# A change to a kernel

A Trainium2 kernel in Tile for eight cores. Each change is traced through the code before it is run; then its result is given, and at the end why.

## The inputs

From the reference program:

~~~python
D_MODEL = 1024
BATCH = 1
SEQ = 512
DEPTH = 2
D_MIX = D_MODEL
A_WIDTH = D_MIX // 2
B_WIDTH = D_MIX - A_WIDTH
A_HEADS = 4
A_HEAD_DIM = A_WIDTH // A_HEADS
CHUNK = 128
B_HEADS = 4
B_VAL_DIM = B_WIDTH // B_HEADS
B_KEY_DIM = B_VAL_DIM // 2
QK_WIDTH = B_HEADS * B_KEY_DIM
GATE_RANK = 16
GATE_NORMALIZER = 16.0
N_IN = 2 * A_WIDTH + 2 * QK_WIDTH + 2 * B_WIDTH + 2 * GATE_RANK
D_FF = 2816
CONV_WIDTH = 3
EPS = 1e-6
kernel_name = "hybrid_gmlp_gla_convffn_encoder"
_drawn_inputs = setup_float32
def setup_float32(seed: int = 0) -> dict:
    key = jax.random.key(0)
    ks = jax.random.split(key, 20)
    f32 = jnp.float32
    nrm = lambda k, shape, scale: jax.random.normal(k, shape, f32) * scale
    return {
        "x": nrm(ks[0], (BATCH, SEQ, D_MODEL), 1.0),
        "g_mix": 1.0 + nrm(ks[1], (DEPTH, D_MODEL), 0.02),
        "w_in": nrm(ks[2], (DEPTH, D_MODEL, N_IN), D_MODEL ** -0.5),
        "w_s": nrm(ks[3], (DEPTH, A_HEADS, CHUNK, CHUNK), CHUNK ** -0.5),
        "b_s": 1.0 + nrm(ks[4], (DEPTH, A_HEADS, CHUNK), 0.1),
        "ln_g": 1.0 + nrm(ks[5], (DEPTH, A_HEADS, A_HEAD_DIM), 0.02),
        "ln_b": nrm(ks[6], (DEPTH, A_HEADS, A_HEAD_DIM), 0.02),
        "w_gate_f": nrm(ks[7], (DEPTH, GATE_RANK, QK_WIDTH), GATE_RANK ** -0.5),
        "b_gate_f": nrm(ks[8], (DEPTH, QK_WIDTH), 0.1),
        "w_gate_b": nrm(ks[9], (DEPTH, GATE_RANK, QK_WIDTH), GATE_RANK ** -0.5),
        "b_gate_b": nrm(ks[10], (DEPTH, QK_WIDTH), 0.1),
        "g_gla": 1.0 + nrm(ks[11], (DEPTH, B_HEADS, B_VAL_DIM), 0.02),
        "w_out": nrm(ks[12], (DEPTH, D_MIX, D_MODEL), D_MIX ** -0.5),
        "g_ffn": 1.0 + nrm(ks[13], (DEPTH, D_MODEL), 0.02),
        "w_up": nrm(ks[14], (DEPTH, D_MODEL, 2 * D_FF), D_MODEL ** -0.5),
        "conv_w": nrm(ks[15], (DEPTH, CONV_WIDTH, 2 * D_FF), CONV_WIDTH ** -0.5),
        "conv_b": nrm(ks[16], (DEPTH, 2 * D_FF), 0.02),
        "w_down": nrm(ks[17], (DEPTH, D_FF, D_MODEL), D_FF ** -0.5),
        "g_final": 1.0 + nrm(ks[18], (D_MODEL,), 0.02),
    }
def setup_float32(seed=0):
    import zlib
    import numpy as np
    out = dict(_drawn_inputs(seed))
    spreads = {}
    factors = {'ln_g': 4.7,
     'ln_b': 4.745,
     'b_gate_f': 3.6,
     'b_gate_b': 3.343,
     'g_gla': 5.315,
     'g_ffn': 2.988,
     'conv_b': 3.093,
     'g_final': 2.906}
    for name, (base, spread) in spreads.items():
        noise = np.random.default_rng([zlib.crc32(name.encode()), seed]).standard_normal(out[name].shape)
        drawn = base * np.exp(spread * noise) if base else spread * noise
        out[name] = __import__('jax').numpy.asarray(drawn.astype(out[name].dtype))
    for name, factor in factors.items():
        out[name] = (out[name] * factor).astype(out[name].dtype)
    return out
def setup_inputs():
    return {k: jnp.asarray(v).astype(jnp.bfloat16) for k, v in setup_float32(0).items()}
~~~

## The kernel

This version passes the check below. Parts that the changes do not touch are left out, as marked.

~~~python
import ml_dtypes
import numpy as np
import concourse.bass as bass
from concourse import mybir
S = 512
HW_TILES = ((0, 128), (128, 128), (256, 96))
D_FF = 2816
EPS = 1e-6
ALL8 = ("core_a", "core_b", "hbm")
HEAD = ("core_a", "core_b")
LNEXP = "natural_log_exp_and_others"
GELU = "gelu_and_others"
def input_shard_spec():
    return {
# ... lines 15 to 17 left out
        "g_final": (ALL8,),
# ... lines 19 to 22 left out
        "ln_g": (None, HEAD, None),
        "ln_b": (None, HEAD, None),
# ... lines 25 to 30 left out
def _tables():
    bf = ml_dtypes.bfloat16
    ident = np.eye(128, dtype=np.float32).astype(bf)
# ... lines 34 to 37 left out
    masks = np.concatenate([mf, mf, mb, mb], axis=1).astype(bf)
# ... lines 39 to 51 left out
    return ident, masks, tab.reshape(2, 128, 30)
def kernel(tc, ins, outs):
    nc = tc.nc
    bf = mybir.dt.bfloat16
    f32 = mybir.dt.float32
    i32 = mybir.dt.int32
    A = mybir.ActivationFunctionType
    O = mybir.AluOpType
    out = outs[0]
    PE, ACT, DVE, POOL, SP = nc.tensor, nc.scalar, nc.vector, nc.gpsimd, nc.sync
# ... lines 62 to 65 left out
    pid_sp = nc.sync.partition_id()
    pid_v = nc.vector.partition_id()
    half_sp = pid_sp % 2
    head_sp = pid_sp // 2
# ... lines 70 to 75 stand in the diff
        cst = es.enter_context(tc.sbuf_pool(name="cst", bufs=1))
        big = es.enter_context(tc.sbuf_pool(name="big", bufs=1))
        wk = es.enter_context(tc.sbuf_pool(name="wk", bufs=2))
        wk1 = es.enter_context(tc.sbuf_pool(name="wk1", bufs=1))
        psp = es.enter_context(tc.psum_pool(name="psp", bufs=8))
        def ps(name, dt=f32):
            if dt == f32:
                return psp.tile([128, 512], f32, name=name, tag="ps")
            return psp.tile([128, 1024], dt, name=name, tag="ps")
        E = mybir.EngineType
        es.enter_context(
            tc.manual_schedule(engines={E.PE, E.Activation, E.DVE, E.SP, E.Pool})
        )
        ACT.preload_act_table_set(LNEXP)
        wz = cst.tile([128, 512], bf, name="wz")
        DVE.memset(wz[:], 0.0)
        def warm(n):
            p = ps("warm")
            for _ in range(n):
                PE.matmul(p[:], wz[:, 0:128], wz[:], start=True, stop=True)
        warm(6)
        xin = cst.tile([128, 4, 128], bf, name="xin")
        SP.dma_start(out=xin[:], in_=ins["x"][0].rearrange("(n p) c -> p n c", p=128))
        vga = cst.tile([2, 128], bf, name="vga")
        ACT.dma_start(out=vga[:], in_=ins["g_mix"][:, :])
        ident = cst.tile([128, 128], bf, name="ident")
        SP.dma_start(out=ident[:], in_=ident_d[:, :])
        wkr, wq2, wv, wva, wu, wg = [], [], [], [], [], []
        wgate, wo, wupg, wupv, wdn = [], [], [], [], []
        for l in range(2):
            wkr.append(big.tile([128, 8, 96], bf, name=f"wkr{l}"))
            wq2.append(big.tile([128, 8, 128], bf, name=f"wq2{l}"))
            wva.append(big.tile([128, 8, 128], bf, name=f"wva{l}"))
            wv.append(big.tile([128, 8, 128], bf, name=f"wv{l}"))
            wu.append(big.tile([128, 8, 128], bf, name=f"wu{l}"))
            wg.append(big.tile([128, 8, 128], bf, name=f"wg{l}"))
            wo.append(big.tile([128, 2, 4, 128], bf, name=f"wo{l}"))
            wupg.append(big.tile([128, 8, 352], bf, name=f"wupg{l}"))
# ... lines 114 to 129 stand in the diff
                POOL.tensor_copy(ap, src)
        def load_gate(l, eng):
            eng.dma_start(out=wgate[l][64:80, 0:64], in_=ins["w_gate_f"][l])
            eng.dma_start(out=wgate[l][80:96, 64:128], in_=ins["w_gate_b"][l])
            eng.dma_start(out=wgate[l][97:98, 0:64], in_=ins["b_gate_f"][l][None, :])
            eng.dma_start(out=wgate[l][97:98, 64:128], in_=ins["b_gate_b"][l][None, :])
        def load_kr(l, src=None):
            after(wkr[l][0:1, 0, 0:1], src)
            SP.dma_start(out=wkr[l][:, :, 64:96], in_=win[l][:, :, 2560:2592])
            SP.dma_start(out=wkr[l][:, :, 0:64], in_=win[l][:, :, bass.ds(head_sp * 64 + 1280, 64)])
        def load_seg(t, l, off, src=None):
            after(t[0:1, 0, 0:1], src)
            SP.dma_start(out=t[:], in_=win[l][:, :, bass.ds(head_sp * 128 + off, 128)])
        def load_u(l, src=None):
            load_seg(wu[l], l, 0, src)
        def load_va(l, src=None):
            load_seg(wva[l], l, 512, src)
        def load_q(l, src=None):
            after(wq2[l][0:1, 0, 0:1], src)
            SP.dma_start(out=wq2[l][:, :, 0:64], in_=win[l][:, :, bass.ds(head_sp * 64 + 1024, 64)])
        def load_v(l, src=None):
            load_seg(wv[l], l, 1536, src)
        def load_g(l, src=None):
            load_seg(wg[l], l, 2048, src)
        def load_wo(l, src=None):
            after(wo[l][0:1, 0, 0, 0:1], src)
            SP.dma_start(
                out=wo[l][:], in_=ins["w_out"][l].rearrange("(a h p) c -> p a h c", a=2, h=4)
            )
        def load_up(l, src=None):
            w = ins["w_up"][l].rearrange("(k p) c -> p k c", p=128)
            after(wupg[l][0:1, 0, 0:1], src)
            SP.dma_start(out=wupg[l][:], in_=w[:, :, bass.ds(pid_sp * 352, 352)])
            SP.dma_start(out=wupv[l][:], in_=w[:, :, bass.ds(pid_sp * 352 + D_FF, 352)])
        def load_dn(l, src=None):
            d = ins["w_down"][l].rearrange("(r q) c -> q r c", r=8)
            after(wdn[l][0:1, 0, 0, 0:1], src)
# ... lines 167 to 173 stand in the diff
        DVE.memset(ones_e[:], 1.0 / 128)
        eps = cst.tile([128, 1], f32, name="eps")
        DVE.memset(eps[:], EPS)
        c8 = cst.tile([8, 128], bf, name="c8")
        DVE.memset(c8[:], 1.0 / 1024)
        sgn = cst.tile([128, 2], f32, name="sgn")
# ... lines 180 to 191 left out
        shared = (
            [t[:] for t in xg_all[:2] + ss_all + mix_all] + [t[:] for t in hid_all] + [fss_all[:]]
        )
        NSEM = 4 * 4 + 2 * 2 + 2 * 4 + 4
# ... lines 196 to 201 stand in the diff
            sem_i[0] += 1
            inc = cc.remote_dma_broadcast_einops(dst, src, repeat=pattern, remote_sem=sem)
            cc.wait_inc(sem, inc, acquire=[acquire])
        def rsqrt(dst, src, tmp):
            ACT.activation(tmp, src, A.Ln, bias=eps[0 : src.shape[0], :])
            ACT.activation(dst, tmp, A.Exp, scale=-0.5)
        def send_x(i, add):
            ssrs = []
            sqs = []
            for hf in range(2):
                xg = wk.tile([128, 256], bf, name="xg")
                x_new = add(hf, xg)
                bcast(xg_all[i][:, hf], xg[:], "R p f -> S p R f", xg_all[i][:, hf])
                sq = wk.tile([128, 256], bf, name="sq")
                ACT.activation(sq[:], x_new[:], A.Square)
                sqs.append(sq)
            warm(2)
            for hf in range(2):
                pss = ps("pss")
                PE.matmul(pss[0:1, 0:256], ones[:, 0:1], sqs[hf][:], start=True, stop=True)
# ... lines 222 to 224 left out
                warm(1 if hf == 0 else 3)
            return xg
        def add_into(xT, pxs, g):
            xTg = [wk1.tile([128, 256], f32, name=f"xTg{hf}") for hf in range(2)]
            xn = [wk.tile([128, 256], f32, name=f"xT{hf}") for hf in range(2)]
            for hf in range(2):
                POOL.tensor_scalar(xTg[hf][:], xT[hf][:], g, None, O.mult)
            def add(hf, xg):
                DVE.scalar_tensor_tensor(xg[:], pxs[hf][:, 0:256], g, xTg[hf][:], O.mult, O.add)
                DVE.tensor_tensor(xn[hf][:], pxs[hf][:, 0:256], xT[hf][:], O.add)
                return xn[hf]
            return xn, add
        def recv_rstd(i, hf, rstd):
            prs = ps("prs")
            PE.matmul(prs[:, 0:256], c8[:], ss_all[i][:, hf], start=True, stop=True)
            rln = wk.tile([128, 256], f32, name="rln")
            rsqrt(rstd[:, hf], prs[:, 0:256], rln[:])
        px0 = ps("xT0", bf)
        for n in range(4):
            PE.transpose(px0[:, n * 128 : (n + 1) * 128], xin[:, n, :], ident[:])
        pga = ps("vgaT", bf)
        PE.transpose(pga[:, 0:2], vga[:], ident[0:2, 0:2])
        cga = cst.tile([128, 2], f32, name="cga")
        DVE.tensor_copy(cga[:], pga[:, 0:2])
        xT = [wk.tile([128, 256], f32, name=f"xT{hf}") for hf in range(2)]
        def first(hf, xg):
            src = px0[:, hf * 256 : hf * 256 + 256]
            DVE.tensor_scalar(xg[:], src, cga[:, 0:1], None, O.mult)
            DVE.tensor_copy(xT[hf][:], src)
# ... lines 254 to 264 stand in the diff
        SP.dma_start(
            out=tab[:],
            in_=tab_d[bass.ds(half_sp, 1), :, :].rearrange("o p (t k) -> (o p) t k", t=5),
        )
        ws_raw = cst.tile([128, 2, 128], bf, name="ws_raw")
# ... lines 270 to 282 stand in the diff
            SP.dma_start(
                out=cw[l * 4 : l * 4 + 3],
                in_=ins["conv_w"][l].rearrange("t (g c) -> t g c", g=2)[:, :, bass.ds(off, 352)],
            )
            SP.dma_start(
                out=cw[l * 4 + 3 : l * 4 + 4],
                in_=ins["conv_b"][l : l + 1].rearrange("t (g c) -> t g c", g=2)[:, :, bass.ds(off, 352)],
# ... lines 290 to 325 stand in the diff
            for gv in range(2):
                for j, (o, n) in enumerate(HW_TILES):
                    PE.transpose(
                        p[0:n, (gv * 3 + j) * 8 : (gv * 3 + j) * 8 + 8], cw[:, gv, o : o + n], ident[0:8, 0:8]
                    )
            for gv in range(2):
                for lo, hi, n in ((0, 2, 128), (2, 3, 96)):
                    DVE.tensor_scalar(
# ... lines 334 to 337 left out
                        O.mult,
                    )
            for lo, hi, n in ((0, 2, 128), (2, 3, 96)):
                DVE.tensor_scalar(cgh[0:n, lo:hi, :], cwT[0:n, 0, lo:hi, 3:8:4], 0.5, None, O.mult)
        def gate_diag(l):
            t = wk1.tile([128, 3, 3, 128], bf, name="dg")
            for j, (o, n) in enumerate(HW_TILES):
                DVE.tensor_tensor(
                    t[0:n, j],
                    ident[0:n, :].unsqueeze(1).broadcast_to([n, 3, 128]),
                    cwT[0:n, 0, j, 4 * l : 4 * l + 3].unsqueeze(2).broadcast_to([n, 3, 128]),
                    O.mult,
                )
            return t
        for l in range(2):
            xa = xg_all[2 * l]
            pkr = ps("p_kr")
            rstd = wk1.tile([128, 2, 256], bf, name="rstd")
            rln2 = wk1.tile([128, 512], f32, name="rln2")
            for hf in range(2):
                for k in range(8):
                    PE.matmul(
                        pkr[0:96, hf * 256 : hf * 256 + 256],
                        wkr[l][:, k, :],
                        xa[:, hf, k, :],
                        start=k == 0,
# ... lines 364 to 369 stand in the diff
                    )
                    rsqrt(rstd[:].rearrange("p a f -> p (a f)"), prs[:], rln2[:])
            hT = [big.tile([128, 8, 256], bf, name=f"hT{hf}", tag=f"h{hf}") for hf in range(2)]
            def scale_h(eng, hf, off):
                for r in range(0, 8, 4):
                    eng.tensor_tensor(
                        hT[hf][:, r : r + 4, :],
                        xa[:, bass.ds(off, 1), r : r + 4, :].rearrange("p o r f -> p (o r) f"),
                        rstd[:, bass.ds(off, 1), :].broadcast_to([128, 4, 256]),
                        O.mult,
                    )
            def proj(p, w, m, hf):
                for k in range(8):
# ... lines 383 to 389 stand in the diff
            em = wk1.tile([128, 4, 128], f32, name="em")
            ep = wk1.tile([128, 2, 128], f32, name="ep")
            kb = wk1.tile([64, 512], bf, name="kb")
            pu = ps("p_u")
            u = wk1.tile([128, 256], bf, name="u")
            va = wk1.tile([128, 2, 128], f32, name="va")
            th = wk1.tile([128, 256], f32, name="th")
            vb = wk1.tile([128, 4, 128], bf, name="vb")
            kinv = wk1.tile([128, 4, 128], bf, name="kinv")
            qdec = wk1.tile([128, 2, 128], bf, name="qdec")
            qc = wk1.tile([128, 2, 3, 128], bf, name="qc")
            def kr(dst, lo, n, off):
                DVE.tensor_tensor(
                    dst,
                    pkr[lo : lo + n].rearrange("p (a n i) -> p a n i", a=2, n=2)[:, bass.ds(off, 1)].rearrange(
                        "p o n i -> p (o n) i"
                    ),
                    rstd[lo : lo + n]
                    .rearrange("p a (n i) -> p a n i", n=2)[:, bass.ds(off, 1)]
                    .rearrange("p o n i -> p (o n) i"),
                    O.mult,
                )
            pzs = [None, None]
            def gate_z(c):
                pzs[c] = ps("p_z")
                z = pzs[c][:, 0:260].rearrange("p (n i) -> p n i", n=2)
                PE.matmul(z[0:64], wgate[l][64:98, 0:64], rT[64:98, 2 * c : 2 * c + 2, 1:131], start=True, stop=True)
                PE.matmul(z[64:128], wgate[l][64:98, 64:128], rT[64:98, 2 * c : 2 * c + 2, 0:130], start=True, stop=True)
                a = ab[:, 2 * c : 2 * c + 2, :]
                ACT.activation(a, z, A.Abs)
                ACT.activation(a, a, A.Exp, scale=-1.0)
                ACT.activation(a, a, A.Ln, bias=1.0)
                DVE.scalar_tensor_tensor(la[:, 2 * c : 2 * c + 2, :], z, 0.0, a, O.min, O.subtract)
                DVE.tensor_tensor_scan(
                    pre[:, 2 * c : 2 * c + 2, :].rearrange("p n i -> p (n i)"),
                    reset[:].rearrange("p n i -> p (n i)"),
                    la[:, 2 * c : 2 * c + 2, :].rearrange("p n i -> p (n i)"),
                    0.0,
# ... lines 428 to 434 stand in the diff
                        PE.matmul(
                            pv[:, n * 128 : (n + 1) * 128],
                            hT[half][:, k, (n % 2) * 128 : (n % 2) * 128 + 128],
                            wv[l][:, k, :],
# ... lines 439 to 444 stand in the diff
            scale_h(POOL, 1, oth_p)
            for c, off in ((0, half_v), (1, oth_v)):
# ... lines 447 to 452 stand in the diff
                    PE.matmul(
                        pva[:, n * 128 : (n + 1) * 128],
                        hT[0][:, k, n * 128 : n * 128 + 128],
                        wva[l][:, k, :],
# ... lines 457 to 473 stand in the diff
                    pk[:, c * 256 : c * 256 + 256].rearrange("p (n i) -> p n i", n=2),
# ... lines 475 to 481 stand in the diff
                tab[:, 0:4, :].rearrange("p t k -> p k t"),
# ... lines 483 to 496 stand in the diff
            for c in range(2):
                POOL.tensor_tensor(
                    qc[:, c],
                    qdec[:, c, :].unsqueeze(1).broadcast_to([128, 3, 128]),
# ... lines 501 to 513 stand in the diff
                    PE.matmul(
                        psc[:, c * 128 : (c + 1) * 128],
                        kinv[d * 64 : d * 64 + 64, c, :],
                        qdec[d * 64 : d * 64 + 64, c, :],
# ... lines 518 to 537 stand in the diff
                others = [m for m in range(4) if m != c]
                PE.matmul(o_, vb[:, c, :], sc[:, c, :], start=True, stop=False)
# ... lines 540 to 594 stand in the diff
            DVE.scalar_tensor_tensor(sg[:], po[:, 0:256], ghalf[:, l : l + 1], sg[:], O.mult, O.mult)
            DVE.tensor_tensor(mxb[:], ro[:], sg[:], O.mult)
            bcast(mix_all[l][:, :, 1, :], mxb[:], "R p f -> S p R f", mix_all[l][:, :, 1, :])
# ... lines 598 to 606 stand in the diff
                            pxs[s][:, 0:256],
                            wo[l][:, ab_, h, :],
                            mix_all[l][:, 2 * h + s, ab_, :],
                            start=ab_ == 0 and h == 0,
                            stop=ab_ == 1 and h == 3,
                        )
            xT, add = add_into(xT, pxs, col[:, l : l + 1])
            mark = send_x(2 * l + 1, add)
            if l == 0:
                load_dn(0, mark[0:1, 0:1])
                load_kr(1)
                load_u(1)
                load_gate(1, SP)
            xf = xg_all[2 * l + 1]
            rstd = wk1.tile([128, 2, 256], bf, name="rstd")
            pz0 = [ps("p_upg"), ps("p_upv")]
            def up0(hf, gv):
                for k in range(8):
                    PE.matmul(
                        pz0[gv][:, hf * 256 : hf * 256 + 256],
                        (wupg, wupv)[gv][l][:, k, 0:128],
                        xf[:, hf, k, :],
                        start=k == 0,
# ... lines 630 to 636 stand in the diff
            )
# ... lines 638 to 643 stand in the diff
            def scale_h2(eng, hf, r):
                eng.tensor_tensor(
                    h2[hf][:, r : r + 4, :],
                    xf[:, hf, r : r + 4, :],
                    rstd[:, hf : hf + 1, :].broadcast_to([128, 4, 256]),
                    O.mult,
                )
            rstd_f = rstd[:].rearrange("p a f -> p (a f)")
# ... lines 652 to 665 stand in the diff
                            pz[gv][0:n, hf * 256 : hf * 256 + 256],
                            (wupg, wupv)[gv][l][:, k, o : o + n],
                            h2[hf][:, k, :],
# ... lines 669 to 675 stand in the diff
                ACT.activation(z1[0:n, a:b], src[0:n, a:b], A.Identity, scale=c_[:, 1:2], bias=c_[:, 3:4])
                lo, hi = max(a, 1), min(b, 511)
                DVE.scalar_tensor_tensor(
                    z1[0:n, lo:b], src[0:n, lo - 1 : b - 1], c_[:, 0:1], z1[0:n, lo:b], O.mult, O.add
                )
                DVE.scalar_tensor_tensor(
                    z1[0:n, a:hi], src[0:n, a + 1 : hi + 1], c_[:, 2:3], z1[0:n, a:hi], O.mult, O.add
                )
            def gate_conv(j, zg, pc, a, b):
                n = HW_TILES[j][1]
                lo, hi = max(a, 1), min(b, 511)
                PE.matmul(pc[0:n, a:b], dg[0:n, j, 1, 0:n], zg[0:n, a:b], start=True, stop=False)
                PE.matmul(pc[0:n, lo:b], dg[0:n, j, 0, 0:n], zg[0:n, lo - 1 : b - 1], start=False, stop=False)
                PE.matmul(pc[0:n, a:hi], dg[0:n, j, 2, 0:n], zg[0:n, a + 1 : hi + 1], start=False, stop=True)
            def act(j, pc, z1, a, b):
                n = HW_TILES[j][1]
                th2 = wk.tile([128, 512], f32, name="th2")
                ACT.activation(
                    th2[0:n, a:b], pc[0:n, a:b], A.Tanh, scale=0.5, bias=cgh[0:n, j, l : l + 1]
                )
                DVE.scalar_tensor_tensor(
                    z1[0:n, a:b], pc[0:n, a:b], cwT[0:n, 0, j, 4 * l + 3 : 4 * l + 4], z1[0:n, a:b], O.add, O.mult
                )
                hid = wk.tile([128, 512], bf, name=f"hid{a}")
                DVE.scalar_tensor_tensor(hid[0:n, a:b], th2[0:n, a:b], 1.0, z1[0:n, a:b], O.add, O.mult)
                dst = hid_all[2][0:n, a // 256] if j == 2 else hid_all[j][0:n]
                bcast(dst, hid[0:n, a:b], "R p f -> S p R f", dst)
                return hid
            def new_z():
                return wk.tile([128, 512], f32, name="z1")
            def copy_g(j, pz):
                n = HW_TILES[j][1]
# ... lines 708 to 750 stand in the diff
                        PE.matmul(
                            pfs[hf][:, 0:256],
                            wdn[l][0:n, j, r, :],
                            rhs,
# ... lines 755 to 761 stand in the diff
                load_g(1)
                load_wo(1)
                load_up(1)
# ... lines 765 to 768 left out
        for hf in range(2):
            xg = wk.tile([128, 256], bf, name="xg")
            x_new = add(hf, xg)
            sq = wk.tile([128, 256], bf, name="sq")
            ACT.activation(sq[:], x_new[:], A.Square)
            p = ps("finT", bf)
            for n in range(2):
                PE.transpose(p[:, n * 128 : (n + 1) * 128], xg[:, n * 128 : (n + 1) * 128], ident[:])
# ... lines 777 to 779 left out
            pss = ps("pss")
            for n in range(2):
                PE.matmul(pss[:, n : n + 1], sq[:, n * 128 : (n + 1) * 128], ones[:, 0:1], start=True, stop=True)
            DVE.tensor_copy(fss[hf][:], pss[:, 0:2])
            bcast(fss_all[:, hf], fss[hf][:], "R p n -> S p R n", fss_all[:, hf])
        for hf in range(2):
            tot = wk.tile([128, 2], f32, name="tot")
            DVE.tensor_reduce(tot[:], fss_all[:, hf].rearrange("p r n -> p n r"), mybir.AxisListType.X, O.add)
            fr = wk.tile([128, 2], f32, name="fr")
            ACT.activation(fr[:], tot[:], A.Ln, bias=eps[:], scale=1.0 / 1024)
            ACT.activation(fr[:], fr[:], A.Exp, scale=-0.5)
            for q in range(2):
                n = 2 * hf + q
                ot = (wupg, wupv)[hf][0][:].rearrange("p k c -> p (k c)")[:, q * 1024 : q * 1024 + 1024]
                src = fin_all[:, n].rearrange("p r c -> p (r c)")
                DVE.tensor_scalar(ot, src, fr[:, q : q + 1], None, O.mult)
                SP.dma_start(out=out[0, n * 128 : (n + 1) * 128, :], in_=ot)
~~~

## The check

Each version is built for the chip and then run in the instruction-level simulator with its race detector on. The run must end, and the outputs must be finite and agree with the reference within bounds. A version can fail by a data race, a semaphore race, a deadlock, NaN or inf, wrong values, a read of memory that it has not written, or a refusal by the build. The simulator fills memory that was never written with NaN and refuses most reads of bytes that still belong to an earlier tile. Tile gives a tile its slot at its first write; tiles of one tag take their slots in the order in which the code first writes them, while other ready work may be reordered; a deadlock over slots is found when the kernel is built.

## Change 1, to the kernel above

~~~diff
--- before.py
+++ after.py
@@ -70,6 +70,8 @@
     half_v = nc.vector.snap(pid_v % 2)
     oth_v = nc.vector.snap(1 - pid_v % 2)
     oth_p = nc.gpsimd.snap(1 - nc.gpsimd.partition_id() % 2)
+    half_p = nc.gpsimd.snap(nc.gpsimd.partition_id() % 2)
+    half_t = nc.tensor.snap(nc.tensor.partition_id() % 2)
     from contextlib import ExitStack
     es = ExitStack()
     with es:
@@ -114,16 +116,9 @@
             wupv.append(big.tile([128, 8, 352], bf, name=f"wupv{l}"))
             wdn.append(big.tile([128, 3, 8, 128], bf, name=f"wdn{l}"))
             t = big.tile([128, 128], bf, name=f"wgate{l}")
-            POOL.memset(t[64:128, :], 0.0)
-            POOL.memset(t[96:97, :], 30000.0)
             wgate.append(t)
         rT = cst.tile([128, 4, 132], bf, name="rT")
-        POOL.memset(rT[64:128], 0.0)
-        POOL.memset(rT[96:98], 1.0)
-        POOL.memset(rT[96:97, :, 2:130], 0.0)
         reset = cst.tile([128, 2, 130], bf, name="reset")
-        POOL.memset(reset[:], 1.0)
-        POOL.memset(reset[:, :, 0:1], 0.0)
         win = [ins["w_in"][l].rearrange("(k p) c -> p k c", p=128) for l in range(2)]
         def after(ap, src):
             if src is not None:
@@ -167,7 +162,7 @@
             for j, (o, n) in enumerate(HW_TILES):
                 SP.dma_start(out=wdn[l][0:n, j], in_=d[o : o + n])
         load_kr(0)
-        load_gate(0, ACT)
+        load_q(0)
         ones = cst.tile([128, 128], bf, name="ones")
         DVE.memset(ones[:], 1.0)
         ones_e = cst.tile([128, 128], bf, name="ones_e")
@@ -196,6 +191,16 @@
         cc = es.enter_context(
             tc.collective(replica_groups=[list(range(8))], shared_outs=shared, sems=NSEM)
         )
+        for t in wgate:
+            POOL.memset(t[64:128, :], 0.0)
+            POOL.memset(t[96:97, :], 30000.0)
+        POOL.memset(rT[64:96, :, 0:2], 0.0)
+        POOL.memset(rT[64:96, :, 130:132], 0.0)
+        POOL.memset(rT[96:98], 1.0)
+        POOL.memset(rT[96:97, :, 2:130], 0.0)
+        POOL.memset(reset[:], 1.0)
+        POOL.memset(reset[:, :, 0:1], 0.0)
+        load_gate(0, ACT)
         sem_i = [0]
         def bcast(dst, src, pattern, acquire):
             sem = cc.sems[sem_i[0]]
@@ -254,11 +259,10 @@
             return xT[hf]
         mark = send_x(0, first)
         mk = mark[0:1, 0:1]
-        load_u(0, mk)
+        load_g(0, mk)
+        load_u(0)
         load_va(0)
-        load_q(0)
         load_v(0)
-        load_g(0)
         masks = cst.tile([128, 4, 128], bf, name="masks")
         SP.dma_start(out=masks[:], in_=masks_d[:, :].rearrange("p (a i) -> p a i", a=4))
         tab = cst.tile([128, 5, 6], f32, name="tab")
@@ -270,13 +274,15 @@
         SP.dma_start(out=ws_raw[:], in_=ins["w_s"][:, 0].rearrange("l i j -> i l j"))
         bs_row = cst.tile([1, 2, 128], bf, name="bs_row")
         SP.dma_start(out=bs_row[:], in_=ins["b_s"][:, 0, :].unsqueeze(0))
-        load_wo(0)
-        vec = cst.tile([9, 128], bf, name="vec")
+        lng = cst.tile([128, 2, 128], bf, name="lng")
+        SP.dma_start(out=lng[:], in_=ins["ln_g"][:, 0, :].unsqueeze(0).broadcast_to([128, 2, 128]))
+        lnb = cst.tile([128, 2, 128], bf, name="lnb")
+        SP.dma_start(out=lnb[:], in_=ins["ln_b"][:, 0, :].unsqueeze(0).broadcast_to([128, 2, 128]))
+        vec = cst.tile([5, 128], bf, name="vec")
         SP.dma_start(out=vec[0:2, :], in_=ins["g_ffn"][:, :])
         SP.dma_start(out=vec[2:4, :], in_=ins["g_gla"][:, 0, :])
-        SP.dma_start(out=vec[4:6, :], in_=ins["ln_g"][:, 0, :])
-        SP.dma_start(out=vec[6:8, :], in_=ins["ln_b"][:, 0, :])
-        SP.dma_start(out=vec[8:9, :], in_=ins["g_final"][None, :])
+        SP.dma_start(out=vec[4:5, :], in_=ins["g_final"][None, :])
+        load_wo(0)
         cw = cst.tile([8, 2, 352], bf, name="cw")
         off = pid_sp * 352
         for l in range(2):
@@ -290,36 +296,17 @@
             )
         load_up(0)
         wsT = cst.tile([128, 2, 128], bf, name="wsT")
-        ctab = cst.tile([128, 2, 128], f32, name="ctab")
         cwT = cst.tile([128, 2, 3, 8], f32, name="cwT")
-        col = cst.tile([128, 9], f32, name="col")
+        col = cst.tile([128, 5], f32, name="col")
         ghalf = cst.tile([128, 2], f32, name="ghalf")
         def setup_ws():
             p = ps("vecT", bf)
-            PE.transpose(p[:, 0:9], vec[:], ident[0:9, 0:9])
-            DVE.tensor_copy(col[:], p[:, 0:9])
+            PE.transpose(p[:, 0:5], vec[:], ident[0:5, 0:5])
+            for l in range(2):
+                PE.transpose(p[:, 128 + l * 128 : 256 + l * 128], ws_raw[:, l, :], ident[:])
+            DVE.tensor_copy(col[:], p[:, 0:5])
             DVE.tensor_scalar(ghalf[:], col[:, 2:4], 0.5, None, O.mult)
-            p = ps("wsT", bf)
-            for l in range(2):
-                PE.transpose(p[:, l * 128 : (l + 1) * 128], ws_raw[:, l, :], ident[:])
-            DVE.tensor_copy(wsT[:], p[:, 0:256].rearrange("p (l i) -> p l i", l=2))
-            pr = ps("rowsum")
-            PE.matmul(pr[:, 0:256], ones[:], wsT[:].rearrange("p l i -> p (l i)"), start=True, stop=True)
-            pb = ps("bsbc")
-            PE.matmul(
-                pb[:, 0:256], ones[0:1, :], bs_row[:].rearrange("p l i -> p (l i)"), start=True, stop=True
-            )
-            bsb = cst.tile([128, 2, 128], f32, name="bsb")
-            DVE.tensor_copy(bsb[:], pb[:, 0:256].rearrange("p (l i) -> p l i", l=2))
-            for l in range(2):
-                DVE.scalar_tensor_tensor(
-                    ctab[:, l, :],
-                    pr[:, l * 128 : (l + 1) * 128],
-                    col[:, 6 + l : 7 + l],
-                    bsb[:, l, :],
-                    O.mult,
-                    O.add,
-                )
+            DVE.tensor_copy(wsT[:], p[:, 128:384].rearrange("p (l i) -> p l i", l=2))
         cgh = cst.tile([128, 3, 2], f32, name="cgh")
         def setup_cw():
             p = ps("cwT", bf)
@@ -364,6 +351,7 @@
                         stop=k == 7,
                     )
                 if hf == 0:
+                    warm(2)
                     prs = ps("prs")
                     PE.matmul(
                         prs[:], c8[:], ss_all[2 * l][:].rearrange("p a f -> p (a f)"), start=True, stop=True
@@ -383,7 +371,7 @@
                     PE.matmul(
                         p[0:m, hf * 256 : hf * 256 + 256], w[:, k, :], hT[hf][:, k, :], start=k == 0, stop=k == 7
                     )
-            POOL.tensor_copy(wq2[l][:, :, 64:128], wq2[l][:, :, 0:64])
+            DVE.tensor_copy(wq2[l][:, :, 64:128], wq2[l][:, :, 0:64])
             la = wk1.tile([128, 4, 130], f32, name="la")
             ab = wk1.tile([128, 4, 130], f32, name="ab")
             pre = wk1.tile([128, 4, 130], f32, name="pre")
@@ -428,7 +416,16 @@
                     O.mult,
                     O.add,
                 )
-            pva, pq, pv, pk, pg = ps("p_va"), ps("p_q"), ps("p_v"), ps("p_k"), None
+            pva, pq, pv, pk, pg = ps("p_va"), ps("p_q"), ps("p_v"), ps("p_k"), ps("p_g")
+            def raw(p, w):
+                for k in range(8):
+                    PE.matmul(
+                        p[:, 0:256],
+                        w[:, k, :],
+                        xa[:, bass.ds(half_t, 1), k, :].rearrange("p o f -> p (o f)"),
+                        start=k == 0,
+                        stop=k == 7,
+                    )
             def values(half):
                 for n in range(2 * half, 2 * half + 2):
                     for k in range(8):
@@ -439,6 +436,7 @@
                             start=k == 0,
                             stop=k == 7,
                         )
+            raw(pq, wq2[l])
             kr(rT[64:96, 0:2, 2:130], 64, 32, half_v)
             kr(rT[64:96, 2:4, 2:130], 64, 32, oth_v)
             scale_h(DVE, 0, half_v)
@@ -447,6 +445,7 @@
                 kr(kb[:, c * 256 : c * 256 + 256].rearrange("p (n i) -> p n i", n=2), 0, 64, off)
             gate_z(0)
             gate_z(1)
+            raw(pg, wg[l])
             proj(pu, wu[l], 128, 0)
             for n in range(2):
                 for k in range(8):
@@ -457,17 +456,22 @@
                         start=k == 0,
                         stop=k == 7,
                     )
-            proj(pq, wq2[l], 128, 0)
             for d in range(2):
                 PE.matmul(pk[d * 64 : d * 64 + 64, :], ident[0:64, 0:64], kb[:], start=True, stop=True)
             values(0)
             values(1)
             ACT.activation(ep[:], pre[:, 0:2, 1:129], A.Exp, scale=sgn[:, 0:1])
+            epr = wk1.tile([128, 2, 128], f32, name="epr")
+            POOL.tensor_tensor(
+                epr[:].rearrange("p n i -> p (n i)"),
+                ep[:].rearrange("p n i -> p (n i)"),
+                rstd[:, bass.ds(half_p, 1), :].rearrange("p o f -> p (o f)"),
+                O.mult,
+            )
             for c in range(2):
                 ACT.activation(
                     em[:, 2 * c : 2 * c + 2], pre[:, 2 * c : 2 * c + 2, 1:129], A.Exp, scale=sgn[:, 1:2]
                 )
-            ACT.activation(vb[:, 0:2], pv[:, 0:256].rearrange("p (n e) -> p n e", n=2), A.Copy)
             def inv(c):
                 DVE.tensor_tensor(
                     kinv[:, 2 * c : 2 * c + 2],
@@ -475,7 +479,6 @@
                     em[:, 2 * c : 2 * c + 2],
                     O.mult,
                 )
-            inv(0)
             ct = wk1.tile([128, 6, 4], f32, name="ct")
             DVE.tensor_tensor(
                 ct[:],
@@ -483,14 +486,16 @@
                 pre[:, :, 129:130].rearrange("p n o -> p o n").broadcast_to([128, 6, 4]),
                 O.mult,
             )
+            inv(0)
             cx = wk1.tile([128, 6], f32, name="cx")
             DVE.tensor_reduce(cx[:], ct[:], mybir.AxisListType.X, O.add)
             ce = wk1.tile([128, 6], f32, name="ce")
             ACT.activation(ce[:], cx[:], A.Exp, scale=1.0 / 16)
+            ACT.activation(vb[:, 0:2], pv[:, 0:256].rearrange("p (n e) -> p n e", n=2), A.Copy)
             ACT.preload_act_table_set(GELU)
             inv(1)
             DVE.scalar_tensor_tensor(
-                qdec[:], pq[:, 0:256].rearrange("p (n i) -> p n i", n=2), 0.125, ep[:], O.mult, O.mult
+                qdec[:], pq[:, 0:256].rearrange("p (n i) -> p n i", n=2), 0.125, epr[:], O.mult, O.mult
             )
             cm = wk1.tile([128, 6], f32, name="cm")
             POOL.tensor_tensor(cm[:], ce[:], tab[:, 4, :], O.mult)
@@ -501,13 +506,17 @@
                     cm[:, 3 * c : 3 * c + 3].unsqueeze(2).broadcast_to([128, 3, 128]),
                     O.mult,
                 )
+            pgs = wk1.tile([128, 256], f32, name="pgs")
+            DVE.tensor_tensor(
+                pgs[:], pg[:, 0:256], rstd[:, bass.ds(half_v, 1), :].rearrange("p o f -> p (o f)"), O.mult
+            )
             pt = ps("p_kt", bf)
             for n in range(4):
                 PE.transpose(pt[:, n * 128 : (n + 1) * 128], kinv[:, n, :], ident[:])
             kt = wk1.tile([128, 4, 128], bf, name="kt")
+            DVE.tensor_copy(vb[:, 2:4], pv[:, 256:512].rearrange("p (n e) -> p n e", n=2))
             DVE.tensor_copy(kt[:], pt[:, 0:512].rearrange("p (n e) -> p n e", n=4))
-            DVE.tensor_copy(vb[:, 2:4], pv[:, 256:512].rearrange("p (n e) -> p n e", n=2))
-            sc = wk1.tile([128, 4, 128], bf, name="sc")
+            pscs = []
             for d in range(2):
                 psc = ps("p_s")
                 for c in range(2):
@@ -518,20 +527,60 @@
                         start=True,
                         stop=True,
                     )
-                DVE.tensor_tensor(
-                    sc[:, 2 * d : 2 * d + 2, :],
-                    psc[:, 0:256].rearrange("p (a i) -> p a i", a=2),
-                    masks[:, 2 * d : 2 * d + 2, :],
-                    O.mult,
-                )
+                pscs.append(psc)
             pd = ps("p_d")
             for n in range(4):
                 PE.matmul(pd[:, n * 128 : (n + 1) * 128], kt[:, n, :], vb[:, n, :], start=True, stop=True)
             ds = wk1.tile([128, 4, 128], bf, name="ds")
             ACT.activation(va[:], pva[:, 0:256].rearrange("p (n e) -> p n e", n=2), A.Gelu)
             ACT.activation(ds[:], pd[:].rearrange("p (n e) -> p n e", n=4), A.Copy)
-            pg = ps("p_g")
-            proj(pg, wg[l], 128, 0)
+            ACT.activation(th[:], pgs[:], A.Tanh, scale=0.5)
+            ACT.activation(u[:], pu[:, 0:256], A.Gelu)
+            ACT.preload_act_table_set(LNEXP)
+            if l == 0:
+                setup_ws()
+            st = wk1.tile([128, 2, 6], f32, name="st")
+            mv = wk1.tile([128, 2, 2], f32, name="mv")
+            var = wk1.tile([128, 2], f32, name="var")
+            rs = wk1.tile([128, 2], f32, name="rs")
+            nt = wk1.tile([128, 2], f32, name="nt")
+            sc = wk1.tile([128, 4, 128], bf, name="sc")
+            sg = wk1.tile([128, 256], f32, name="sg")
+            vc = wk1.tile([128, 2, 128], f32, name="vc")
+            vh = wk1.tile([128, 2, 128], bf, name="vh")
+            def mask(d):
+                DVE.tensor_tensor(
+                    sc[:, 2 * d : 2 * d + 2, :],
+                    pscs[d][:, 0:256].rearrange("p (a i) -> p a i", a=2),
+                    masks[:, 2 * d : 2 * d + 2, :],
+                    O.mult,
+                )
+            def center(n):
+                DVE.scalar_tensor_tensor(
+                    vc[:, n, :], va[:, n, :], mv[:, n, 0:1], lng[:, l, :], O.subtract, O.mult
+                )
+            mask(0)
+            for n in range(2):
+                DVE.bn_stats(st[:, n, :], va[:, n, :])
+            for n in range(2):
+                DVE.bn_aggr(mv[:, n, :], st[:, n, :])
+            mask(1)
+            DVE.tensor_scalar(var[:], mv[:, :, 1], EPS, None, O.add)
+            center(0)
+            DVE.tensor_scalar(rs[:].bitcast(i32), var[:].bitcast(i32), 1, None, O.arith_shift_right)
+            center(1)
+            DVE.tensor_scalar(
+                rs[:].bitcast(i32), rs[:].bitcast(i32), -1.0, float(0x5F3759DF), O.mult, O.add
+            )
+            for _ in range(2):
+                DVE.tensor_tensor(nt[:], rs[:], rs[:], O.mult)
+                DVE.scalar_tensor_tensor(nt[:], nt[:], -0.5, var[:], O.mult, O.mult)
+                DVE.scalar_tensor_tensor(rs[:], nt[:], 1.5, rs[:], O.add, O.mult)
+            for n in range(2):
+                DVE.scalar_tensor_tensor(
+                    vh[:, n, :], vc[:, n, :], rs[:, n : n + 1], lnb[:, l, :], O.mult, O.add
+                )
+            DVE.scalar_tensor_tensor(sg[:], th[:], 1.0, pgs[:], O.add, O.mult)
             po = ps("p_o")
             for c in range(2):
                 o_ = po[:, c * 128 : (c + 1) * 128]
@@ -540,55 +589,18 @@
                 PE.matmul(o_, vb[:, c, :], sc[:, 2 + c, :], start=False, stop=False)
                 for x, m in enumerate(others):
                     PE.matmul(o_, ds[:, m, :], qc[:, c, x, :], start=False, stop=x == 2)
-            ACT.activation(u[:], pu[:, 0:256], A.Gelu)
-            ACT.activation(th[:], pg[:, 0:256], A.Tanh, scale=0.5)
             so = wk1.tile([128, 256], bf, name="so")
             ACT.activation(so[:], po[:, 0:256], A.Square)
-            ACT.preload_act_table_set(LNEXP)
+            pm = ps("p_m")
+            for n in range(2):
+                o_ = pm[:, n * 128 : (n + 1) * 128]
+                PE.matmul(o_, ones[0:1, :], bs_row[:, l, :], start=True, stop=False)
+                PE.matmul(o_, vh[:, n, :], wsT[:, l, :], start=False, stop=True)
             pn = ps("p_n")
             PE.matmul(pn[:, 0:256], ones_e[:], so[:], start=True, stop=True)
-            st = wk1.tile([128, 2, 6], f32, name="st")
-            mv = wk1.tile([128, 2, 2], f32, name="mv")
-            for n in range(2):
-                DVE.bn_stats(st[:, n, :], va[:, n, :])
-            for n in range(2):
-                DVE.bn_aggr(mv[:, n, :], st[:, n, :])
-            var = wk1.tile([128, 2], f32, name="var")
-            DVE.tensor_scalar(var[:], mv[:, :, 1], EPS, None, O.add)
-            rs = wk1.tile([128, 2], f32, name="rs")
-            nt = wk1.tile([128, 2], f32, name="nt")
-            DVE.tensor_scalar(rs[:].bitcast(i32), var[:].bitcast(i32), 1, None, O.arith_shift_right)
-            DVE.tensor_scalar(
-                rs[:].bitcast(i32), rs[:].bitcast(i32), -1.0, float(0x5F3759DF), O.mult, O.add
-            )
-            for _ in range(2):
-                DVE.tensor_tensor(nt[:], rs[:], rs[:], O.mult)
-                DVE.scalar_tensor_tensor(nt[:], nt[:], -0.5, var[:], O.mult, O.mult)
-                DVE.scalar_tensor_tensor(rs[:], nt[:], 1.5, rs[:], O.add, O.mult)
-            vh = wk1.tile([128, 2, 128], bf, name="vh")
-            for n in range(2):
-                DVE.tensor_scalar(
-                    vh[:, n, :], va[:, n, :], mv[:, n, 0:1], rs[:, n : n + 1], O.subtract, O.mult
-                )
-            if l == 0:
-                setup_ws()
-            pm = ps("p_m")
-            for n in range(2):
-                PE.matmul(pm[:, n * 128 : (n + 1) * 128], vh[:, n, :], wsT[:, l, :], start=True, stop=True)
-            sg = wk1.tile([128, 256], f32, name="sg")
-            DVE.scalar_tensor_tensor(sg[:], th[:], 1.0, pg[:, 0:256], O.add, O.mult)
             mxa = wk1.tile([128, 256], bf, name="mxa")
             mxb = wk1.tile([128, 256], bf, name="mxb")
-            ma = wk1.tile([128, 2, 128], f32, name="ma")
-            DVE.scalar_tensor_tensor(
-                ma[:],
-                pm[:, 0:256].rearrange("p (n i) -> p n i", n=2),
-                col[:, 4 + l : 5 + l],
-                ctab[:, l, :].unsqueeze(1).broadcast_to([128, 2, 128]),
-                O.mult,
-                O.add,
-            )
-            DVE.tensor_tensor(mxa[:], ma[:].rearrange("p n i -> p (n i)"), u[:], O.mult)
+            DVE.tensor_tensor(mxa[:], pm[:, 0:256], u[:], O.mult)
             bcast(mix_all[l][:, :, 0, :], mxa[:], "R p f -> S p R f", mix_all[l][:, :, 0, :])
             ro = wk1.tile([128, 256], f32, name="ro")
             rsqrt(ro[:], pn[:, 0:256], ro[:])
@@ -598,9 +610,11 @@
             if l == 0:
                 setup_cw()
             dg = gate_diag(l)
-            warm(8)
+            warm(6)
             pxs = [ps("p_x0"), ps("p_x1")]
             for ab_ in range(2):
+                if ab_:
+                    warm(2)
                 for s in range(2):
                     for h in range(4):
                         PE.matmul(
@@ -630,7 +644,6 @@
                         stop=k == 7,
                     )
             up0(0, 1)
-            up0(0, 0)
             prs = ps("prs")
             PE.matmul(
                 prs[:], c8[:], ss_all[2 * l + 1][:].rearrange("p a f -> p (a f)"), start=True, stop=True
@@ -638,6 +651,7 @@
             rln2 = wk1.tile([128, 512], f32, name="rln2")
             rsqrt(rstd[:].rearrange("p a f -> p (a f)"), prs[:], rln2[:])
             ACT.preload_act_table_set(GELU)
+            up0(0, 0)
             up0(1, 1)
             up0(1, 0)
             h2 = [big.tile([128, 8, 256], bf, name=f"h2{hf}", tag=f"h{hf}") for hf in range(2)]
@@ -652,14 +666,13 @@
             scale_h2(DVE, 0, 0)
             scale_h2(DVE, 0, 4)
             scale_h2(POOL, 1, 4)
-            scale_h2(DVE, 1, 0)
             zr = wk1.tile([128, 512], f32, name="zr")
             DVE.tensor_tensor(zr[:], pz0[1][:], rstd_f, O.mult)
             zg0 = wk.tile([128, 512], bf, name="zg")
             DVE.tensor_tensor(zg0[:], pz0[0][:], rstd_f, O.mult)
-            def up(j, order):
+            scale_h2(DVE, 1, 0)
+            def up(j, pz, order):
                 o, n = HW_TILES[j]
-                pz = [ps("p_upg"), ps("p_upv")]
                 for gv, hf in order:
                     for k in range(8):
                         PE.matmul(
@@ -669,7 +682,6 @@
                             start=k == 0,
                             stop=k == 7,
                         )
-                return pz
             def val(j, src, a, b, z1):
                 n = HW_TILES[j][1]
                 c_ = cwT[0:n, 1, j, 4 * l : 4 * l + 4]
@@ -708,43 +720,37 @@
                 zg = wk.tile([128, 512], bf, name="zg")
                 ACT.activation(zg[0:n], pz[0][0:n], A.Copy)
                 return zg
-            pz1 = up(1, ((1, 0), (0, 0), (1, 1), (0, 1)))
+            pz1 = [ps("p_upg"), ps("p_upv")]
+            up(1, pz1, ((1, 0), (0, 0)))
             z1 = new_z()
             val(0, zr, 0, 512, z1)
             pc = ps("p_c")
             gate_conv(0, zg0, pc, 0, 512)
             act(0, pc, z1, 0, 512)
-            pz2 = up(2, ((1, 0), (1, 1)))
+            up(1, pz1, ((1, 1), (0, 1)))
             z1 = new_z()
             val(1, pz1[1], 0, 512, z1)
             zg1 = copy_g(1, pz1)
+            pz2 = [ps("p_upg"), ps("p_upv")]
+            up(2, pz2, ((1, 0), (1, 1)))
             pc = ps("p_c")
             gate_conv(1, zg1, pc, 0, 512)
-            for hf in range(2):
-                for k in range(8):
-                    PE.matmul(
-                        pz2[0][0:96, hf * 256 : hf * 256 + 256],
-                        wupg[l][:, k, 256:352],
-                        h2[hf][:, k, :],
-                        start=k == 0,
-                        stop=k == 7,
-                    )
+            up(2, pz2, ((0, 0), (0, 1)))
             act(1, pc, z1, 0, 512)
             z1 = new_z()
             val(2, pz2[1], 0, 512, z1)
             zg2 = copy_g(2, pz2)
-            pc = ps("p_c")
+            pcs = [ps("p_c"), ps("p_c")]
             for a in (0, 256):
-                gate_conv(2, zg2, pc, a, a + 256)
-                hid = act(2, pc, z1, a, a + 256)
+                gate_conv(2, zg2, pcs[a // 256], a, a + 256)
+            for a in (0, 256):
+                hid = act(2, pcs[a // 256], z1, a, a + 256)
             if l == 0:
                 load_q(1, hid[0:1, 511:512])
                 load_va(1)
             ACT.preload_act_table_set(LNEXP)
             pfs = [ps("p_f0"), ps("p_f1")]
             for j, (o, n) in enumerate(HW_TILES):
-                if j == 2:
-                    warm(3)
                 for hf in range(2):
                     for r in range(8):
                         rhs = hid_all[2][0:n, hf, r, :] if j == 2 else hid_all[j][0:n, r, hf * 256 : hf * 256 + 256]
@@ -755,7 +761,7 @@
                             start=j == 0 and r == 0,
                             stop=j == 2 and r == 7,
                         )
-            xT, add = add_into(xT, pfs, cga[:, 1:2] if l == 0 else col[:, 8:9])
+            xT, add = add_into(xT, pfs, cga[:, 1:2] if l == 0 else col[:, 4:5])
             if l == 0:
                 mark = send_x(2, add)
                 load_v(1, mark[0:1, 0:1])
~~~

### Trace

1. Hunks in order.
 - `half_p`, `half_t`: index registers on Pool and PE.
 - The memsets of `wgate`, `rT` and `reset` move below the collective; that of `rT` is narrowed. `load_gate(0, ACT)` moves with them.
 - `load_q(0)` comes early; `load_g(0, mk)` takes the mark.
 - New `lng`, `lnb` [128,2,128] bf16; `vec` becomes 5 rows, `col` 5 columns; `ctab`, `bsb` go.
 - `setup_ws` uses one bank for two kinds of transpose.
 - `warm(2)` in the pkr loop; the `wq2` duplicate moves from Pool to DVE.
 - `raw` projects q and g from unscaled `xa`; `epr` and `pgs` apply rstd.
 - `pscs` holds two score banks; layer norm is rewritten with `vc`; `pm` accumulates the bias.
 - FFN: `up` takes its banks, `up0(0,0)` moves, `pcs` is two banks.

2. Does the narrower `rT` memset leave a byte unwritten that is read? gate_z reads `rT[64:98, 2 * c : 2 * c + 2, 1:131]` and `0:130`. On partitions 64 to 95, columns 0, 1, 130 and 131 are zeroed and columns 2 to 129 come from `kr(rT[64:96, 0:2, 2:130], ...)` and `2:4`, both written before `gate_z(0)`. Partitions 96 and 97 get 1.0, then row 96 columns 2:130 get 0. Rows 98 to 127 are never read. In layer 1 the edge columns keep their zeros, since kr writes only 2:130. Covered.

3. `load_gate(0, ACT)` writes `wgate[0]` rows 64:96 and 97 after the memset loop in program order, so the overlap is a tracked write after write. `load_gate(1, SP)` comes much later. The Pool memsets depend on nothing from ACT, so ACT's wait ends.

4. Who fills `wq2[l][:, :, 64:128]` before `raw(pq, wq2[l])`? `DVE.tensor_copy(wq2[l][:, :, 64:128], wq2[l][:, :, 0:64])` precedes it in program order and reads what load_q writes: early for l=0, and for l=1 by `load_q(1, hid[0:1, 511:512])`. The mark column 511 is written by the a=256 trip of act(2), which is the hid returned. DVE waits only for an SP load whose predecessors are earlier, so no cycle arises.

5. Is `raw` equal to the old projection? hT[0] was `xa[:, half] * rstd[:, half]`, with rstd equal on every partition (the `c8` matmul broadcasts it). rstd depends on the token, which is the output column, so it factors out. For q: `qdec = pq * 0.125 * epr`, `epr = ep * rstd[half_p]`, 256 tokens. For g: `pgs = pg * rstd[half_v]`, and both Tanh and `sg` use pgs. `half_t`, `half_p` and `half_v` are all partition_id % 2. The moving operand is [128,256] and the output 256 fp32 columns, half a bank. epr is Pool on SBUF only, which avoids the PSUM that the Trainium skill's PSUM page denies Pool. The values agree.

6. Could later reads of `xa` meet a remote write? `xg_all[:2]` in `shared` suggests reuse for sends 2 and 3; the definition is left out. Should they share memory, a peer's send 2 follows its receipt of the hid broadcasts, which follow mix. On this core, pq goes through qdec, po and mxb, and pg through pgs, sg and mxb, before `bcast(mix_all[l][:, :, 1, :], ...)`. Both raw reads end before that broadcast. Similarly the moved `up0(0, 0)` feeds zg0, gate_conv and act(0)'s broadcast. Ordered by data.

7. Are there enough ps slots, 8 in all? First writes in layer 0: pkr, warm, prs, pq, pz0, pz1, pg, pu, then pva, pk, pv, pt, psc0, psc1, pd, vecT, po, pm, pn. On the strictest count, reuse eight back: pva would need pkr (last read by kr before gate_z); pk warm; pv prs (rsqrt done); pt pq, read by qdec, which waits for epr; psc0 and psc1 the p_z banks; pd pg, read by pgs before kt on DVE; vecT pu, read by the u Gelu, printed before setup_ws; po pva (va); pm pk (inv); pn pv. In layer 1 there is no vecT, so on that count po would need pu, pm pva and pn pk: also free.
 ACT runs va, ds, th, u: ds waits for pd, which waits for kt and vb on DVE, both printed after pgs. Nothing there waits for ACT's u.

8. FFN banks: p_upv, prs, p_upg, pz1v, pz1g, pc0, pz2v, pc1, then on the same count eight back stand: for pz2g p_upv (zr, done), for pcs0 prs, for pcs1 p_upg (zg0), for p_f0 pz1v (`val(1, ...)`), for p_f1 pz1g (copy_g(1)). All readers are printed earlier and need only earlier PE work. z1 and zg rotate through 2 slots; the third z1 needs act(0), already printed; th2 and hid0 likewise. No cycle.

9. Do split groups in one bank lose partial sums? The PSUM page says that a start clears the bits of the whole bank over the written quadrants. In `up(1, pz1, ...)` the hf=0 group ends with k=7 before hf=1 starts; data stay. The two pm groups, n=0 then n=1, each run start to stop without interleaving. gate_conv for a=0 and a=256 now uses separate banks. po is as before.

10. setup_ws: `p[:, 0:5]` is an odd count of 2-byte outputs. The same page says that the half-word after the last element is zeroed: column 5, which nobody reads. The ws transposes start at column 128, byte 256, word aligned, ending at 384 of 1024. `col` maps 0:2 g_ffn, 2:4 g_gla, 4 g_final; the reads are `col[:, l:l+1]`, `col[:, 2:4]` and `col[:, 4:5]`. These match.

11. Layer norm: va has tokens on partitions and features free; `center` gives (va - mean)·ln_g, with lng broadcast to 128 partitions by a repeating DMA source, which is legal. vh = vc·rs + ln_b. pm = ones[0:1].T @ bs_row, which is b_s[i] on every feature row, plus vh.T @ wsT, giving feature × i. Old: ln_g·pm + rowsum·ln_b + b_s. Equal algebraically; vh is rounded to bf16 either way. rs is finished before vh, and mv before center.

12. New operands: the DVE ops with two SBUF tensors all start at partition 0. Sizes: epr, pgs and vc 1 KiB each, lng and lnb 512 B; ctab, bsb and ma (1 KiB each) leave; growth near 1 KiB. The ACT tables: Tanh and both Gelus lie before `preload_act_table_set(LNEXP)`; the rsqrt comes after.

13. Weighing: no step ended in a fault. The riskiest new access is PE's register-indexed read of `xa`; `DVE.tensor_tensor(mxb[:], ro[:], sg[:], O.mult)` ahead of the mix broadcast closes its reuse hazard. What remains uncertain is the builder's treatment of PE's dynamic operand and the lines left out. The version is expected to pass.

Verdict before the run: it passes the check (chance of passing: 83 in 100).

### Result

The version passed the check.

## Why change 1 passed

A near version read memory that it had not written, or went out of bounds:

~~~text
concourse.bass_interp.WorkerFailure: Worker process crashed during simulation: 4 (exit code 1), 5 (exit code 1), 7 (exit code 1), 8 (exit code 1)
Worker 4 raised RuntimeError: Attempt to read data for sbuf tensor rT_159 (id: 32) accessed memory that's partially uninitialized
(The other workers' errors are in this exception's `raised`, and on stderr.)
~~~

From that version to this one:

~~~diff
--- before.py
+++ after.py
@@ -195,4 +195,6 @@
             POOL.memset(t[64:128, :], 0.0)
             POOL.memset(t[96:97, :], 30000.0)
+        POOL.memset(rT[64:96, :, 0:2], 0.0)
+        POOL.memset(rT[64:96, :, 130:132], 0.0)
         POOL.memset(rT[96:98], 1.0)
         POOL.memset(rT[96:97, :, 2:130], 0.0)
~~~

The place most easily broken is `rT` rows 64 to 95. The earlier kernel cleared rows 64:128 with `POOL.memset(rT[64:128], 0.0)`; the change drops that line. The two `kr` calls write `rT[64:96, 0:2, 2:130]` and `rT[64:96, 2:4, 2:130]`, so columns 2 to 129 only. `gate_z` reads `rT[64:98, 2 * c : 2 * c + 2, 1:131]` for the forward half and `0:130` for the backward half: columns 0 to 130. Columns 0, 1 and 130 on those rows therefore have no writer except the two new lines, `POOL.memset(rT[64:96, :, 0:2], 0.0)` and `POOL.memset(rT[64:96, :, 130:132], 0.0)`.

The near version lacks exactly these two lines and keeps the memsets of rows 96 and 97. Its run stops on a read of `rT_159` as "partially uninitialized". The message names the tensor but no instruction; the reader is likely the first `PE.matmul` of `gate_z(0)`. The rule that decides is the checker's refusal to read unwritten memory. `rT` is a `cst` tile, and the printed lines write only columns 2 to 129 of rows 64 to 95 afterwards, so one clearing serves both layers.

On a chip. No chip run of this version is shown, and a pass in the simulator leaves that open.

The trace in hindsight. The forecast was right. Step 2 decided it: it gave the columns the two kr calls write, the columns gate_z reads and the two memsets that fill the rest, which is the near version's fault. Step 7 lists the first writes as "prs, pq, pz0, pz1, pg, pu, then pva, pk, pv". In the code `pva[...]` is written right after `proj(pu, wu[l], 128, 0)`, then pk, then pv; that order matches, and the step's own pairs eight back follow from it. The passing run settles the doubt about PE's dynamic operand in `raw` for the builder and simulator. Step 6 rested on the left-out definition of `xg_all`.

To carry over. When a whole-tile clear is narrowed, take the bounds of every later read and subtract what other writers fill; each remaining column and row, such as the edge columns of `rT`, needs its own write.
